# A change to a kernel

A Trainium2 kernel in Tile. Each change is traced through the code before it is run; then its result is given, and at the end why.

## The inputs

From the reference program:

~~~python
D_MODEL = 1024
BATCH = 1
SEQ = 128
DEPTH = 2
DEC_BATCH = 1
DEC_SEQ = 512
PAST_LEN = 128
GRID_W = 64
F_GROUPS = 4
F_GROUP_W = 128
F_W = F_GROUPS * F_GROUP_W
CONV_W = 512
CONV_K = 31
N_HEADS = 8
QK_NOPE = 64
QK_ROPE = 32
V_DIM = 64
QK_DIM = QK_NOPE + QK_ROPE
Q_LORA = 384
KV_LORA = 256
ROPE_BASE = 10000.0
Q_BLOCK = 128
N_BRANCH = 3
IN_COLS = F_W + 2 * CONV_W + Q_LORA + KV_LORA + QK_ROPE
D_FF = 2816
FFN_K = 3
EPS = 1e-6
kernel_name = 'hybrid_fourier_conformer_mla_prefix_dit'
~~~

The reference program's inputs, by name, type and shape:

~~~text
x_prompt: float32 [1, 128, 1024]
x_sample: float32 [1, 512, 1024]
cache_ckv: float32 [1, 2, 128, 256]
cache_krope: float32 [1, 2, 128, 32]
c: float32 [1, 1024]
c_ctx: float32 [1024]
ada_w: float32 [2, 1024, 6144]
ada_b: float32 [2, 6144]
norm1_g: float32 [2, 1024]
norm2_g: float32 [2, 1024]
w_in: float32 [2, 1024, 2208]
w_gate: float32 [2, 1024, 3072]
b_gate: float32 [2, 3072]
w_fourier: float32 [2, 512, 1024]
conv_dw: float32 [2, 31, 512]
conv_dw_b: float32 [2, 512]
conv_ln_g: float32 [2, 512]
conv_ln_b: float32 [2, 512]
w_conv_out: float32 [2, 512, 1024]
q_norm_g: float32 [2, 384]
w_q_up: float32 [2, 384, 768]
kv_norm_g: float32 [2, 256]
w_kv_up: float32 [2, 256, 1024]
qk_q_g: float32 [2, 96]
qk_k_g: float32 [2, 96]
w_mla_out: float32 [2, 512, 1024]
w_out: float32 [2, 1024, 1024]
ffn_up: float32 [2, 1024, 5632]
ffn_dw: float32 [2, 3, 5632]
ffn_dw_b: float32 [2, 5632]
ffn_down: float32 [2, 2816, 1024]
~~~

## The kernel

This version passes the check below. Parts that the changes do not touch are left out, as marked.

~~~python
# ... lines 1 to 5 stand in the diff
from concourse import mybir
from concourse.masks import make_identity
F32 = mybir.dt.float32
F32R = mybir.dt.float32r
AF = mybir.ActivationFunctionType
ALU = mybir.AluOpType
AX = mybir.AxisListType
DEPTH = 2
D = 1024
NT = 640
# ... lines 16 to 29 left out
PF_SIZES = [
    ("ada_b", 48), ("n1g", 8), ("n2g", 8), ("bg", 24), ("cdw", 124), ("cdb", 4), ("lng", 4), ("lnb", 4),
    ("qng", 3), ("kvng", 2), ("fdw", 132), ("fdb", 44), ("gq", 96), ("gk", 96),
]
PF = {}
_o = 0
for _n, _w in PF_SIZES:
    PF[_n] = (_o, _w)
    _o += _w
# ... lines 39 to 55 stand in the diff
        for m in range(3):
            kmajor("ql", l, m, 8, 128)
        for h in range(2):
            for k in range(2):
                plan.append((("kvu", l, h, k), 512, True))
# ... lines 61 to 68 stand in the diff
        for m in range(4):
            kmajor("f", l, m, 8, 128)
        for h in range(2):
            for kind in ("SC", "CS")[h]:
                plan.append(((kind, l, 0, h), 516, True))
# ... lines 74 to 94 stand in the diff
            j0 += n
    return plan
def load_groups(plan):
    groups = []
    cur, w = [], 0
    for i, (key, width, split) in enumerate(plan):
        if cur and (w + width > LOAD or plan[cur[0]][2] != split):
            groups.append((cur, w))
            cur, w = [], 0
        cur.append(i)
        w += width
    groups.append((cur, w))
    return groups
class Stream:
    def __init__(self, tc, pool, ws, look):
        self.tc, self.nc, self.pool, self.ws = tc, tc.nc, pool, ws
        self.plan = stream_plan()
        self.groups = load_groups(self.plan)
        self.where = {}
        off = 0
        for gi, (members, w) in enumerate(self.groups):
            c = 0
            for i in members:
                self.where[i] = (gi, c)
                c += self.plan[i][1]
        self.offs = []
        off = 0
        for members, w in self.groups:
            self.offs.append(off)
# ... lines 124 to 133 left out
            t = self.pool.tile([128, LOAD], F32, tag="raw", name=f"raw{self.next_load}", bufs=3)
# ... lines 135 to 140 left out
    def _ready_to(self, i):
        nc = self.nc
        while self.next_ready <= i and self.next_ready < len(self.plan):
# ... lines 144 to 146 left out
            key, w, split = self.plan[j]
            raw = self.loaded[gi]
            if split:
                hi = self.pool.tile([128, CH], F32R, tag="whi", name=f"whi{j}")
                lo = self.pool.tile([128, CH], F32R, tag="wlo", name=f"wlo{j}")
                nc.scalar.copy(hi[:, :w], raw[:, c : c + w])
# ... lines 153 to 159 left out
    def get(self, *key):
        assert self.plan[self.pos][0] == key, (self.plan[self.pos][0], key)
# ... lines 162 to 164 left out
        last = i
        while last + 1 < len(self.plan) and last < i + self.look and self.plan[last + 1][2]:
            last += 1
        self._ready_to(last)
        return self.ready.pop(i)
class Kern:
    def __init__(self, tc, ctx, A, O):
        self.tc, self.nc, self.ctx, self.A, self.O = tc, tc.nc, ctx, A, O
        nc = self.nc
        E = ctx.enter_context
        self.cst = E(tc.tile_pool(name="cst", bufs=1))
        self.lay = E(tc.tile_pool(name="lay", bufs=1))
# ... lines 177 to 183 stand in the diff
    def nm(self, s):
# ... lines 185 to 191 stand in the diff
        return self.tc.tile_pool(name=self.nm(name), bufs=bufs, side="left", reuse_waits="tile")
    def xt(self, w=NT, dt=F32, name="x"):
        return self.xp.tile([128, NT], dt, tag="x", name=self.nm(name))
    @staticmethod
    def v2(p, n=320):
        return p.rearrange("p (a b) -> p a b", a=2)[:, :, :n]
    @staticmethod
    def halves(t):
        return t.rearrange("p (a b) -> p a b", a=2)
    def setup(self):
# ... lines 202 to 205 left out
        for k in range(KT):
            t = self.xt()
            nc.sync.dma_start(out=t, in_=A["xT"][:, k, :])
            self.x.append(t)
        self.ident = c.tile([128, 128], F32, name="ident")
        make_identity(nc, self.ident)
# ... lines 212 to 215 left out
        self.pf = c.tile([128, DEPTH, NPF], F32, name="pf")
# ... lines 217 to 221 left out
        th = c.tile([128, 8, 2], F32, name="cth")
        nc.scalar.activation(th, cc, AF.Tanh, scale=0.5)
        nc.vector.scalar_tensor_tensor(th, th, 1.0, cc, op0=ALU.add, op1=ALU.mult)
        self.cpad = c.tile([128, 8, 32], F32, name="cpad")
        nc.gpsimd.memset(self.cpad, 0.0)
        nc.vector.tensor_scalar(self.cpad[:, :, 0:2], th, 0.5, None, op0=ALU.mult)
    def par(self, l, name):
# ... lines 229 to 239 stand in the diff
                nc.tensor.matmul(
# ... lines 241 to 249 stand in the diff
        dst = self.mods[l][:, g * 16 : (g + 1) * 16, :].rearrange("p (j b) v -> p j b v", j=4)
# ... lines 251 to 256 stand in the diff
        t = tmp("rt")
        pv = self.v2(p, w)
        yv, tv = self.halves(y), self.halves(t)
        nc.scalar.activation(yv, pv, AF.Ln, scale=1.0 / n, bias=self.eps[:, 0:1])
        nc.scalar.activation(yv, yv, AF.Exp, scale=-0.5)
        nc.vector.scalar_tensor_tensor(tv, yv, -0.5 / n, yv, op0=ALU.mult, op1=ALU.mult)
        nc.vector.scalar_tensor_tensor(tv, pv, n * EPS, tv, op0=ALU.add, op1=ALU.mult)
        nc.vector.scalar_tensor_tensor(yv, tv, 1.5, yv, op0=ALU.add, op1=ALU.mult)
        return y
    def rstd_small(self, pool, ss, n, shape, tag):
        nc = self.nc
        y = pool.tile(shape, F32, tag=tag + "y", name=self.nm(tag + "y"))
        t = pool.tile(shape, F32, tag=tag + "t", name=self.nm(tag + "t"))
        nc.scalar.activation(y, ss, AF.Ln, scale=1.0 / n, bias=self.eps[:, 0:1])
        nc.scalar.activation(y, y, AF.Exp, scale=-0.5)
        nc.vector.scalar_tensor_tensor(t, y, -0.5 / n, y, op0=ALU.mult, op1=ALU.mult)
        nc.vector.scalar_tensor_tensor(t, ss, n * EPS, t, op0=ALU.add, op1=ALU.mult)
        nc.vector.scalar_tensor_tensor(y, t, 1.5, y, op0=ALU.add, op1=ALU.mult)
# ... lines 275 to 281 left out
    def sumsq(self, tmp, tiles):
        nc = self.nc
        acc = tmp("sqa")
        for k, t in enumerate(tiles):
            if k == 0:
                nc.scalar.activation(acc, t, AF.Square)
            else:
                s = tmp("sq")
                nc.scalar.activation(s, t, AF.Square)
                nc.vector.tensor_tensor(acc, acc, s, op=ALU.add)
        return acc
    def norm(self, l, which, padded):
        nc = self.nc
        base = 0 if which == 1 else 24
        with self.rpool("nrm") as pool:
            def tmp(n):
                return pool.tile([128, NT], F32, tag="nt", name=self.nm(n), bufs=6)
            acc = self.sumsq(tmp, self.x)
            p = self.psum()
            self.colsum(p, acc)
            rs = self.rstd_big(tmp, p, D)
            Am = self.lay.tile([128, 8, 2], F32, tag=f"A{which}", name=self.nm("A"))
            md = self.mods[l]
            g = self.par(l, "n1g" if which == 1 else "n2g").unsqueeze(2).to_broadcast([128, 8, 2])
            nc.vector.scalar_tensor_tensor(Am, md[:, base + 8 : base + 16, :], 1.0, g, op0=ALU.add, op1=ALU.mult)
            hh, hl = [], []
            segs = ((0, 512, 0), (512, 128, 1))
            for k in range(KT):
                a = self.hp.tile([128, 644], F32R, tag="hh", name=self.nm("hh"))
                b = self.hp.tile([128, 644], F32R, tag="hl", name=self.nm("hl"))
                if padded:
                    for z in (a, b):
                        for c0, c1 in ((0, 1), (513, 514), (642, 644)):
                            nc.gpsimd.memset(z[:, c0:c1].bitcast(F32), 0.0)
                t = tmp("nt")
                for o, n, v in segs:
                    q = o + (0 if not padded else (1 if v == 0 else 2))
                    B = md[:, base + k, v : v + 1]
                    nc.vector.scalar_tensor_tensor(
                        t[:, o : o + n], self.x[k][:, o : o + n], Am[:, k, v : v + 1], rs[:, o : o + n],
                        op0=ALU.mult, op1=ALU.mult,
                    )
                    nc.scalar.activation(a[:, q : q + n], t[:, o : o + n], AF.Identity, bias=B)
                    nc.vector.scalar_tensor_tensor(
                        b[:, q : q + n], t[:, o : o + n], B, a[:, q : q + n].bitcast(F32),
                        op0=ALU.add, op1=ALU.subtract,
                    )
                hh.append(a)
                hl.append(b)
        return hh, hl
    def mm3(self, outs, wh, wl, xh, xl, start, stop):
        nc = self.nc
        for i, (w, x) in enumerate(((wh, xh), (wh, xl), (wl, xh))):
# ... lines 335 to 345 left out
                    outs, wh[:, k * M : (k + 1) * M], wl[:, k * M : (k + 1) * M], xh[kk], xl[kk],
                    start and kk == 0, stop and kk == n - 1,
                )
    def split(self, hi, lo, src):
        self.nc.scalar.copy(hi, src)
        self.nc.vector.tensor_tensor(lo, src, hi.bitcast(F32), op=ALU.subtract)
    def layer(self, l):
# ... lines 353 to 360 stand in the diff
                nc.sync.dma_start(out=xd[:, k, :], in_=self.x[k])
            xsrc = xd
# ... lines 363 to 372 stand in the diff
    def attention(self, l, h):
        nc, A, O = self.nc, self.A, self.O
        hh, hl = h
        def xtmp(n):
            return self.xt(name=n)
        gq = self.lay.tile([128, 96], F32, tag="gq", name=self.nm("gq"))
        pgq, pgk = self.par(l, "gq"), self.par(l, "gk")
        sc = 1.0 / math.sqrt(96.0)
        nc.vector.scalar_tensor_tensor(gq[:, 0:64], pgq[:, 0:64], sc, pgk[:, 0:64], op0=ALU.mult, op1=ALU.mult)
        nc.vector.tensor_scalar(gq[:, 64:96], pgq[:, 64:96], sc, None, op0=ALU.mult)
        with self.rpool("qkv") as qv:
# ... lines 384 to 390 stand in the diff
                ca = pp.tile([128, 2, 128], F32, name=self.nm("ca"))
                nc.sync.dma_start(out=ca, in_=A["cckv"][:, l])
                nc.sync.dma_start(out=krt[:, 4, :], in_=A["ckr"][:, l])
                for k in range(2):
                    self.split(ckh[k][:, 512:640], ckl[k][:, 512:640], ca[:, k, :])
                raw = []
                acc = self.xt(name="sqa")
                for m in range(2):
                    p = self.psum()
                    self.gemm(p, l, "kv", m, hh, hl)
                    r = self.xt(name="kvraw")
                    nc.scalar.copy(self.halves(r), self.v2(p))
                    if m == 0:
                        nc.scalar.activation(self.halves(acc), self.v2(p), AF.Square)
                    else:
                        s = self.xt(name="sq")
                        nc.scalar.activation(self.halves(s), self.v2(p), AF.Square)
                        nc.vector.tensor_tensor(acc, acc, s, op=ALU.add)
                    raw.append(r)
                p = self.psum()
# ... lines 411 to 413 left out
                for k in range(2):
                    r = raw[k]
                    nc.vector.scalar_tensor_tensor(r, r, g[:, k : k + 1], rs, op0=ALU.mult, op1=ALU.mult)
                    for o, q, n in ((0, 0, 512), (512, 640, 128)):
                        self.split(ckh[k][:, q : q + n], ckl[k][:, q : q + n], r[:, o : o + n])
                    nc.sync.dma_start(out=O["ckvT"][:, l, k, :], in_=r[:, 512:640])
                p = self.psum()
                self.gemm(p, l, "kr", 0, hh, hl, M=32)
                kr = pp.tile([32, NT], F32, name=self.nm("kr"))
                nc.scalar.copy(self.halves(kr), self.v2(p)[0:32])
                p = self.psum()
                for i in range(5):
                    nc.tensor.transpose(p[:, i * 32 : (i + 1) * 32], kr[:, i * 128 : (i + 1) * 128], self.ident[0:32, 0:32])
                nc.scalar.copy(krt[:, 0:4, :], p[:, 0:128].rearrange("p (i c) -> p i c", i=4))
                nc.scalar.copy(krt[:, 5, :], p[:, 128:160])
                nc.sync.dma_start(out=O["kr"][:, l], in_=krt[:, 5, :])
                ksq = pp.tile([128, 6, 32], F32, name=self.nm("ksq"))
                nc.scalar.activation(ksq, krt, AF.Square)
                kss = pp.tile([128, 6], F32, name=self.nm("kss"))
                nc.vector.tensor_reduce(kss, ksq, axis=AX.X, op=ALU.add)
# ... lines 434 to 465 left out
                for hf in range(2):
                    w = [self.st.get("kvu", l, hf, k) for k in range(2)]
                    for i in range(6):
                        p = self.psum()
                        ts_ = slice(i * 128, (i + 1) * 128)
# ... lines 471 to 477 left out
                        pv = p[:, 0:512].rearrange("p (h c) -> p h c", h=4)
# ... lines 479 to 494 left out
                    nc.vector.tensor_tensor(ssv, ssv, kss.unsqueeze(2).to_broadcast([128, 6, 4]), op=ALU.add)
                    rk = self.rstd_small(pp, ssv, 96, [128, 6, 4], "rk")
                    for i in range(6):
                        kd = kn[i][:, 4 * hf : 4 * hf + 4, :]
                        nc.vector.tensor_tensor(
                            kd[:, :, 0:64], kd[:, :, 0:64], rk[:, i, :].unsqueeze(2).to_broadcast([128, 4, 64]), op=ALU.mult
                        )
                        nc.vector.tensor_tensor(
                            kd[:, :, 64:96], kg[:, i, :].unsqueeze(1).to_broadcast([128, 4, 32]),
                            rk[:, i, :].unsqueeze(2).to_broadcast([128, 4, 32]), op=ALU.mult,
                        )
                for hf in range(2):
                    w = [self.st.get("qu", l, hf, k) for k in range(3)]
                    for i in range(5):
                        p = self.psum()
                        ts_ = slice(i * 128, (i + 1) * 128)
                        for k in range(3):
                            wh, wl = w[k][0][:, 0:384], w[k][1][:, 0:384]
                            ah, al = qlh[k][:, ts_], qll[k][:, ts_]
                            for j, (a, b) in enumerate(((ah, wh), (ah, wl), (al, wh))):
# ... lines 515 to 517 left out
                        pv = p[:, 0:384].rearrange("p (h c) -> p h c", h=4)
                        sq = pp.tile([128, 4, 96], F32, tag="qsq", name=self.nm("qsq"), bufs=1)
                        nc.scalar.activation(sq, pv, AF.Square)
                        ss = pp.tile([128, 4], F32, tag="qss", name=self.nm("qss"), bufs=2)
                        nc.vector.tensor_reduce(ss, sq, axis=AX.X, op=ALU.add)
                        rq = self.rstd_small(pp, ss, 96, [128, 4], "rq")
                        qd = qn[i][:, 4 * hf : 4 * hf + 4, :]
                        nc.vector.tensor_tensor(qd, pv, rq.unsqueeze(2).to_broadcast([128, 4, 96]), op=ALU.mult)
                        nc.vector.tensor_tensor(qd, qd, gq.unsqueeze(1).to_broadcast([128, 4, 96]), op=ALU.mult)
                        if i < 4:
                            qr = qd[:, :, 64:96]
                            t = pp.tile([128, 4, 32], F32, tag="qrt", name=self.nm("qrt"), bufs=2)
                            rp = self.rope[:, i, :].unsqueeze(1)
                            nc.vector.tensor_tensor(
                                t[:, :, 0:16], qr[:, :, 16:32], rp[:, :, 32:48].to_broadcast([128, 4, 16]), op=ALU.mult
                            )
                            nc.vector.tensor_tensor(
                                t[:, :, 16:32], qr[:, :, 0:16], rp[:, :, 48:64].to_broadcast([128, 4, 16]), op=ALU.mult
# ... lines 536 to 621 stand in the diff
        cb = self.par(l, "cdb")
        acc = []
        for m in range(4):
            a = mp.tile([128, UCW], F32, tag="cacc", name=self.nm("cacc"), bufs=4)
            for t in range(NTAP):
                ws = w[:, m * NTAP + t : m * NTAP + t + 1]
                if t == 0:
                    nc.vector.tensor_scalar(a, up[m][:, 0:UCW], ws, cb[:, m : m + 1], op0=ALU.mult, op1=ALU.add)
                else:
                    nc.vector.scalar_tensor_tensor(a, up[m][:, t : t + UCW], ws, a, op0=ALU.mult, op1=ALU.add)
                yield
            acc.append(a)
# ... lines 634 to 636 left out
        nc.vector.tensor_tensor(s, acc[0], acc[1], op=ALU.add)
        nc.vector.tensor_tensor(s, s, acc[2], op=ALU.add)
        nc.vector.tensor_tensor(s, s, acc[3], op=ALU.add)
        p = self.psum()
        self.colsum(p, s, UCW // 2)
        mu = tmp("cmu")
        nc.scalar.activation(self.halves(mu), self.v2(p, UCW // 2), AF.Copy, scale=1.0 / 512)
        yield
# ... lines 645 to 647 left out
        p = self.psum()
        self.colsum(p, sq, UCW // 2)
        rs = self.rstd_big(tmp, p, 512, UCW // 2)
        yield
        gh = self.lay.tile([128, 8], F32, tag="gh", name=self.nm("gh"))
        o0 = PF["lng"][0]
        nc.vector.tensor_scalar(gh, self.pf[:, l, o0 : o0 + 8], 0.5, None, op0=ALU.mult)
        for m in range(4):
            z = acc[m]
            nc.vector.scalar_tensor_tensor(z, z, gh[:, m : m + 1], rs, op0=ALU.mult, op1=ALU.mult)
            th = tmp("cth")
            nc.scalar.activation(th, z, AF.Tanh, bias=gh[:, 4 + m : 5 + m])
            nc.scalar.activation(z, z, AF.Identity, bias=gh[:, 4 + m : 5 + m])
            nc.vector.scalar_tensor_tensor(z, th, 1.0, z, op0=ALU.add, op1=ALU.mult)
            for o, q, n in ((0, 0, 512), (527, 512, 128)):
                self.split(U[0][m][:, q : q + n], U[1][m][:, q : q + n], z[:, o : o + n])
            yield
    def mixers(self, l, h, oT, xsrc):
        nc, tc = self.nc, self.tc
# ... lines 667 to 674 stand in the diff
            def b640(n):
                return [r640("b", F32R, 16) for _ in range(n)]
            U = (b640(4), b640(4))
            up = []
            cp = ctx.enter_context(self.rpool("cnv"))
            for m in range(4):
                u = cp.tile([128, UPW], F32, tag="up", name=self.nm("up"), bufs=5)
                for c0, c1 in ((0, 15), (527, 542), (670, 686)):
                    nc.gpsimd.memset(u[:, c0:c1], 0.0)
                p = self.psum()
                self.gemm(p, l, "g", m, hh, hl)
                th = r640("gt", F32, 2)
                nc.scalar.activation(self.halves(th), self.v2(p), AF.Sigmoid)
                p = self.psum()
                self.gemm(p, l, "a", m, hh, hl)
                for pc, tc_, n, uc in ((0, 0, 320, 15), (512, 320, 192, 335), (704, 512, 128, 542)):
                    nc.vector.tensor_tensor(u[:, uc : uc + n], th[:, tc_ : tc_ + n], p[:, pc : pc + n], op=ALU.mult)
                up.append(u)
            bg = self.conv_gen(l, cp, up, U)
            def fill(n):
                for _ in range(n):
                    next(bg, None)
            yh, yl = b640(4), b640(4)
# ... lines 698 to 707 stand in the diff
                x = []
                for k in range(KT):
                    t = self.xt()
                    nc.sync.dma_start(out=t, in_=xsrc[:, k, :])
                    x.append(t)
                self.x = x
# ... lines 714 to 720 stand in the diff
                with self.rpool("mm") as mm:
                    mh, ml = [], []
                    for m in range(8):
                        mh.append(mm.tile([128, NT], F32R, tag="mh", name=self.nm("mh"), bufs=8))
                        ml.append(mm.tile([128, NT], F32R, tag="ml", name=self.nm("ml"), bufs=8))
# ... lines 726 to 731 stand in the diff
                        self.addx(m, p, g1h, ((0, 0, 320, 0), (512, 320, 192, 0), (704, 512, 128, 1)))
    def addx(self, m, p, g, segs):
        for pc, xc, n, v in segs:
            xs = self.x[m][:, xc : xc + n]
            self.nc.vector.scalar_tensor_tensor(
                xs, p[:, pc : pc + n], g[:, m, v : v + 1], xs, op0=ALU.mult, op1=ALU.add
            )
    def gate(self, l, r640, gk, wk, m, hh, hl, yh, yl, bias, out):
        nc = self.nc
        p = self.psum()
        self.gemm(p, l, gk, m, hh, hl)
        th = r640("gt", F32, 2)
        nc.scalar.activation(self.halves(th), self.v2(p), AF.Tanh, scale=0.5, bias=bias)
        p = self.psum()
# ... lines 746 to 748 left out
        nc.vector.scalar_tensor_tensor(
            self.halves(out), self.halves(th), 1.0, self.v2(p), op0=ALU.add, op1=ALU.mult
        )
        return out
    def fourier(self, l, fo, hh, hl, yh, yl, r640, fill):
        nc = self.nc
        fT = []
        for m in range(4):
            p = self.psum()
            self.gemm(p, l, "f", m, hh, hl)
            t = fo.tile([128, NT], F32, tag="fT", name=self.nm("fT"), bufs=4)
            nc.scalar.copy(self.halves(t), self.v2(p))
            fT.append(t)
# ... lines 762 to 765 left out
        def pview(p):
            return self.v2(p, 260).rearrange("p r (g c) -> p r g c", g=2)
        R = self.tb[:, 0:130]
        for i in range(5):
            p = self.psum()
# ... lines 771 to 781 left out
            else:
                tp = fo.tile([128, 520], F32, tag="tp", name=self.nm("tp"))
                nc.scalar.copy(tview(tp), pview(p))
        def wcols(t, pr, kind):
            o, n = {"P": (0, 128), "Q": (128, 128), "K": (256, 2)}[kind]
            return t[:, pr * 260 + o : pr * 260 + o + n]
        ps = [self.psum() for _ in range(2)]
        for hf in range(2):
            for kind in ("SC", "CS")[hf]:
                wh, wl = self.st.get(kind, l, 0, hf)
                for pr in range(2):
                    for i2 in range(2):
                        i = 2 * hf + i2
                        r = slice(i2 * 258, (i2 + 1) * 258)
                        for j, (a, b) in enumerate(((Th, wh), (Th, wl), (Tl, wh))):
                            first = hf == 0 and i2 == 0 and j == 0
                            fin = hf == 1 and i2 == 1 and j == 2
                            if kind == "S":
                                nc.tensor.matmul(
                                    ps[pr][:, 512:770], lhsT=wcols(a[i], pr, "Q"), rhs=b[:, r], start=first, stop=fin
                                )
                            else:
                                nc.tensor.matmul(
                                    ps[pr][0:2, 512:770], lhsT=wcols(a[i], pr, "K"), rhs=b[:, r], start=False, stop=False
                                )
                                nc.tensor.matmul(
                                    ps[pr][:, 0:258], lhsT=wcols(a[i], pr, "P"), rhs=b[:, r], start=first, stop=fin
                                )
        for pr in range(2):
            pq = self.psum()
            Cp, Sp = self.tb[:, 130:196], self.tb[:, 196:262]
            nc.tensor.matmul(pq[:, 0:66], lhsT=wcols(tp, pr, "P"), rhs=Cp, start=True, stop=True)
            nc.tensor.matmul(pq[:, 512:578], lhsT=wcols(tp, pr, "Q"), rhs=Sp, start=True, stop=True)
            nc.tensor.matmul(pq[0:2, 512:578], lhsT=wcols(tp, pr, "K"), rhs=Cp, start=False, stop=True, skip_group_check=True)
            ym = self.xt(name="ym")
            yp = self.xt(name="yp")
            for src, o, L in ((ps[pr], 0, 512), (pq, 512, 128)):
                hw = L // 2 + 1
                pc = r640("gt", F32, 2)
                nc.scalar.copy(pc[:, 0:hw], src[:, 0:hw])
                nc.vector.tensor_tensor(ym[:, o : o + hw], pc[:, 0:hw], src[:, 512 : 512 + hw], op=ALU.subtract)
                nc.vector.tensor_tensor(yp[:, o : o + hw], pc[:, 0:hw], src[:, 512 : 512 + hw], op=ALU.add)
                for d, s in ((ym, yp), (yp, ym)):
                    nc.scalar.copy(d[:, o + hw : o + L], s[:, o + hw - 2 : o : -1])
                    nc.scalar.copy(d[0:2, o + hw : o + L], d[0:2, o + hw - 2 : o : -1])
# ... lines 827 to 837 stand in the diff
        with self.rpool("ffn") as fp:
            j0 = 0
            for part, n in enumerate(PARTS):
                act = []
                for j in range(j0, j0 + n):
                    tt = []
                    for s, kind in enumerate(("upa", "upb")):
                        jj = s * NFF + j
                        p = self.psum()
                        self.gemm(p, l, kind, j, hh, hl, outs=[(p[:, 0:322], 0, 322), (p[:, 512:834], 322, 644)])
                        raw = fp.tile([128, 644], F32, tag="fr", name=self.nm("fr"), bufs=2)
                        nc.scalar.copy(self.halves(raw), self.v2(p, 322))
                        t = fp.tile([128, 644], F32, tag="ft", name=self.nm("ft"), bufs=3)
                        nc.scalar.activation(
                            self.halves(t), self.v2(p, 322), AF.Identity,
                            scale=w[:, 3 * jj + 1 : 3 * jj + 2], bias=fb[:, jj : jj + 1],
                        )
                        for tap, o in ((0, 0), (2, 2)):
                            nc.vector.scalar_tensor_tensor(
                                t[:, 1:643], raw[:, o : o + 642], w[:, 3 * jj + tap : 3 * jj + tap + 1], t[:, 1:643],
                                op0=ALU.mult, op1=ALU.add,
                            )
                        tt.append(t)
                    th = fp.tile([128, 644], F32, tag="fh", name=self.nm("fh"), bufs=2)
                    c = slice(1, 643)
                    nc.scalar.activation(th[:, c], tt[0][:, c], AF.Tanh, scale=0.5)
                    nc.vector.scalar_tensor_tensor(th[:, c], th[:, c], 1.0, tt[0][:, c], op0=ALU.add, op1=ALU.mult)
                    nc.vector.tensor_tensor(th[:, c], th[:, c], tt[1][:, c], op=ALU.mult)
                    a = fp.tile([128, 644], F32R, tag="ah", name=self.nm("ah"), bufs=16)
# ... lines 867 to 872 stand in the diff
                    for q in range(2):
                        wh, wl = self.st.get("dn", l, m, part, q)
                        cnt = 4 if q == 0 else n - 4
                        for k in range(cnt):
                            kk = 4 * q + k
                            self.mm3(
# ... lines 879 to 883 left out
def build(tc, A, O):
    with ExitStack() as ctx:
        K = Kern(tc, ctx, A, O)
        K.setup()
        for l in range(DEPTH):
            K.layer(l)
def fourier_rows():
    rows = []
    for pr in range(2):
        for sign in range(2):
            for j in range(64):
                for g in range(2):
                    b = (2 * pr + g) * 128
                    rows.append(b + (j if sign == 0 else (64 if j == 0 else 128 - j)))
    return np.array(rows)
def tables():
# ... lines 900 to 914 left out
    tb = np.concatenate([R, Cp, Sp], axis=1).astype(np.float32)
# ... lines 916 to 927 left out
def pack(inp):
    f = np.float32
    I = {k: np.asarray(v) for k, v in inp.items()}
# ... lines 931 to 966 left out
    def chunk(key):
# ... lines 968 to 997 left out
        if k == "dn":
            part, q = key[3], key[4]
# ... lines 1000 to 1003 left out
    plan = stream_plan()
# ... lines 1005 to 1043 left out
~~~

## The check

Each version is built for the chip and then run in the instruction-level simulator with its race detector on. The run must end, and the outputs must be finite and agree with the reference within bounds. A version can fail by a data race, a semaphore race, a deadlock, NaN or inf, wrong values, a read of memory that it has not written, or a refusal by the build. The simulator fills memory that was never written with NaN and refuses most reads of bytes that still belong to an earlier tile. Tile gives a tile its slot at its first write; tiles of one tag take their slots in the order in which the code first writes them, while other ready work may be reordered; a deadlock over slots is found when the kernel is built.

## Change 1, to the kernel above

~~~diff
--- before.py
+++ after.py
@@ -1,5 +1,6 @@
 import math
-from contextlib import ExitStack
+from contextlib import ExitStack, contextmanager
+from itertools import chain
 import numpy as np
 import concourse.bass as bass
 import concourse.tile as tile
@@ -39,17 +40,17 @@
 NPF = _o
 def stream_plan():
     plan = []
-    def ada(l, g):
-        for k in range(8):
-            for h in range(4):
-                plan.append((("ada", l, g, k, h), 512, False))
+    def ada(l, g, k):
+        for h in range(4):
+            plan.append((("ada", l, g, k, h), 512, False))
     def kmajor(kind, l, m, n, width):
         half = n // 2 if n * width > CH else n
         for h in range(n // half if n % half == 0 else 1):
             plan.append(((kind, l, m, h), half * width, True))
     for l in range(DEPTH):
         if l == 0:
-            ada(l, 0)
+            for k in range(8):
+                ada(l, 0, k)
         for m in range(2):
             kmajor("kv", l, m, 8, 128)
         kmajor("kr", l, 0, 8, 32)
@@ -61,8 +62,6 @@
         for h in range(2):
             for k in range(3):
                 plan.append((("qu", l, h, k), 384, True))
-        ada(l, 1)
-        ada(l, 2)
         for m in range(4):
             kmajor("g", l, m, 8, 128)
             kmajor("a", l, m, 8, 128)
@@ -74,21 +73,23 @@
         for m in range(8):
             kmajor("gf", l, m, 8, 128)
             plan.append((("wf", l, m, 0), 512, True))
+            ada(l, 1, m)
         for m in range(8):
             kmajor("ga", l, m, 8, 128)
             plan.append((("wa", l, m, 0), 512, True))
+            ada(l, 2, m)
         for m in range(8):
             kmajor("gc", l, m, 8, 128)
             plan.append((("wc", l, m, 0), 512, True))
         for m in range(8):
             kmajor("wo", l, m, 8, 128)
-        if l + 1 < DEPTH:
-            ada(l + 1, 0)
         j0 = 0
         for p, n in enumerate(PARTS):
             for j in range(j0, j0 + n):
                 kmajor("upa", l, j, 8, 128)
                 kmajor("upb", l, j, 8, 128)
+                if l + 1 < DEPTH and j < 8:
+                    ada(l + 1, 0, j)
             for m in range(8):
                 plan.append((("dn", l, m, p, 0), 512, True))
                 plan.append((("dn", l, m, p, 1), (n - 4) * 128, True))
@@ -177,7 +178,7 @@
         self.stg = E(tc.tile_pool(name="stg", bufs=4))
         self.hp = E(tc.tile_pool(name="hp", bufs=8))
         self.xp = E(tc.tile_pool(name="xp", bufs=8))
-        self.ps = E(tc.tile_pool(name="ps", bufs=4, space=bass.MemoryType.PSUM))
+        self.ps = None
         self.dram = E(tc.tile_pool(name="dram", bufs=1, space=bass.MemoryType.DRAM))
         self.n = 0
         self.st = Stream(tc, self.stg, A["ws"], 2)
@@ -185,7 +186,16 @@
         self.n += 1
         return f"{s}_{self.n}"
     def psum(self):
-        return self.ps.tile([128, 1024], F32, tag="ps", name=self.nm("ps"))
+        return self.ps.tile([128, 1024], F32, tag="ps", name=self.nm("ps"), bufs=self.nbig)
+    def psum1(self):
+        return self.ps.tile([128, 512], F32, tag="ps1", name=self.nm("ps1"), bufs=8 - 2 * self.nbig)
+    @contextmanager
+    def psums(self, nbig):
+        old = (self.ps, getattr(self, "nbig", 0))
+        with self.tc.tile_pool(name=self.nm("psp"), bufs=1, space=bass.MemoryType.PSUM, reuse_waits="tile") as p:
+            self.ps, self.nbig = p, nbig
+            yield
+        self.ps, self.nbig = old
     def rpool(self, name, bufs=1):
         return self.tc.tile_pool(name=self.nm(name), bufs=bufs, side="right", reuse_waits="tile")
     def lpool(self, name, bufs=1):
@@ -229,11 +239,14 @@
         o, w = PF[name]
         return self.pf[:, l, o : o + w]
     def ada_group(self, l, g):
+        for _ in self.ada_gen(l, g):
+            pass
+    def ada_gen(self, l, g):
         nc = self.nc
         if g == 0:
             self.mods = getattr(self, "mods", {})
             self.mods[l] = self.cst.tile([128, 48, 2], F32, name=f"mod{l}")
-        p = self.psum()
+        p = self.psum1()
         for k in range(8):
             for j in range(4):
                 w = self.st.get("ada", l, g, k, j)
@@ -241,9 +254,10 @@
                     p[32 * j : 32 * j + 32, 0:512], lhsT=self.cpad[:, k, :], rhs=w,
                     start=(k == 0), stop=(k == 7),
                 )
+            yield
         sb = self.lay.tile([128, 512], F32, tag="adasb", name=self.nm("adasb"))
         nc.scalar.copy(sb, p[:, 0:512])
-        q = self.psum()
+        q = self.psum1()
         for b in range(4):
             nc.tensor.transpose(q[:, b * 128 : (b + 1) * 128], sb[:, b * 128 : (b + 1) * 128], self.ident)
         src = q[:, 0:512].rearrange("p (b j v) -> p j b v", b=4, j=4)[:, :, :, 0:2]
@@ -251,6 +265,7 @@
         ab = self.par(l, "ada_b")[:, g * 16 : (g + 1) * 16]
         abv = ab.rearrange("p (j b) -> p j b", j=4).unsqueeze(3).to_broadcast([128, 4, 4, 2])
         nc.vector.tensor_tensor(dst, src, abv, op=ALU.add)
+        yield
     def rstd_big(self, tmp, p, n, w=320):
         nc = self.nc
         y = tmp("rs")
@@ -353,8 +368,11 @@
         nc, tc, A, O = self.nc, self.tc, self.A, self.O
         last = l == DEPTH - 1
         if l == 0:
-            self.ada_group(0, 0)
-        h = self.norm(l, 1, False)
+            with self.psums(3):
+                self.ada_group(0, 0)
+                h = self.norm(l, 1, False)
+        else:
+            h = self.hnext
         if l > 0:
             xd = self.dram.tile([128, KT, NT], F32, name=f"xd{l}")
             for k in range(KT):
@@ -363,10 +381,14 @@
         else:
             xsrc = A["xT"]
         oT = self.attention(l, h)
-        self.ada_group(l, 1)
-        self.ada_group(l, 2)
-        m = self.mixers(l, h, oT, xsrc)
-        self.ffn(l)
+        with self.psums(3):
+            self.mixers(l, h, oT, xsrc)
+            h2 = self.norm(l, 2, True)
+        with self.psums(3):
+            self.ffn(l, h2)
+        if not last:
+            with self.psums(4):
+                self.hnext = self.norm(l + 1, 1, False)
         if last:
             for k in range(KT):
                 nc.sync.dma_start(out=O["yT"][:, k, :], in_=self.x[k])
@@ -384,7 +406,7 @@
             qn = [qv.tile([128, 8, 96], F32, name=self.nm("qn")) for i in range(5)]
             kn = [qv.tile([128, 8, 96], F32, name=self.nm("kn")) for i in range(6)]
             vv = [qv.tile([128, 4, 256], F32R, name=self.nm("vv")) for i in range(6)]
-            with self.rpool("prep") as pp:
+            with self.psums(4), self.rpool("prep") as pp:
                 ckh = [pp.tile([128, 768], F32R, name=self.nm("ckh")) for _ in range(2)]
                 ckl = [pp.tile([128, 768], F32R, name=self.nm("ckl")) for _ in range(2)]
                 krt = pp.tile([128, 6, 32], F32, name=self.nm("krt"))
@@ -536,86 +558,133 @@
                             )
                             nc.vector.tensor_tensor(qr, qr, rp[:, :, 0:32].to_broadcast([128, 4, 32]), op=ALU.mult)
                             nc.vector.tensor_tensor(qr, qr, t, op=ALU.add)
-            oT = [self.xt(name="oT") for _ in range(4)]
-            with self.rpool("att") as at:
-                for hd in range(8):
-                    self.head(at, hd, qn, kn, vv, oT)
+            oT = self.attend(qn, kn, vv)
         return oT
-    def head(self, at, hd, qn, kn, vv, oT):
-        nc = self.nc
-        odd = hd % 2
-        pq = self.psum()
-        for i in range(5):
-            nc.tensor.transpose(pq[0:96, i * 128 : (i + 1) * 128], qn[i][:, hd, :], self.ident)
-        qh = at.tile([96, NT], F32R, tag="qh", name=self.nm("qh"), bufs=2)
-        ql = at.tile([96, NT], F32R, tag="ql", name=self.nm("ql"), bufs=2)
-        self.split(qh, ql, pq[0:96, 0:640])
-        pk = self.psum()
-        for i in range(6):
-            nc.tensor.transpose(pk[0:96, i * 128 : (i + 1) * 128], kn[i][:, hd, :], self.ident)
-        kh = at.tile([96, 768], F32R, tag="kh", name=self.nm("kh"), bufs=2)
-        kl = at.tile([96, 768], F32R, tag="kl", name=self.nm("kl"), bufs=2)
-        self.split(kh, kl, pk[0:96, 0:768])
-        def softmax(src, shape):
-            mx = at.tile([128, 1], F32, tag="mx", name=self.nm("mx"), bufs=4)
-            nc.vector.tensor_reduce(mx, src, axis=AX.XY if len(shape) == 2 else AX.X, op=ALU.max, negate=True)
-            n = int(np.prod(shape))
-            P = self.xt(name="P")
-            sm = at.tile([128, 1], F32, tag="sm", name=self.nm("sm"), bufs=4)
-            dst = P[:, 0:n] if len(shape) == 1 else P.rearrange("p (a b) -> p a b", a=2)
-            nc.scalar.activation(dst, src, AF.Exp, bias=mx[:, 0:1], accum_out=sm[:, 0:1])
-            rc = at.tile([128, 1], F32, tag="rc", name=self.nm("rc"), bufs=4)
-            nc.vector.reciprocal(rc, sm)
-            nc.gpsimd.tensor_scalar(P[:, 0:n], P[:, 0:n], rc[:, 0:1], 1.0, op0=ALU.mult, op1=ALU.mult)
-            return P
-        def evac(po, n, o0):
-            t = at.tile([128, 256], F32, tag="ot", name=self.nm("ot"), bufs=1)
-            a, b = (slice(64, 128), slice(0, 64)) if odd else (slice(0, 64), slice(64, 128))
-            nc.scalar.copy(t[a, 0:n], po[b, 0:n])
-            return t[a], po[a], a
-        dst = oT[hd // 2]
-        for pr in range(2):
-            ph = at.tile([128, 5, 256], F32R, tag="ph", name=self.nm("ph"), bufs=2)
-            pl = at.tile([128, 5, 256], F32R, tag="pl", name=self.nm("pl"), bufs=2)
-            for u in range(2):
-                i = 2 * pr + u
-                p = self.psum()
-                ts_ = slice(i * 128, (i + 1) * 128)
-                for j, (a, b) in enumerate(((qh, kh), (qh, kl), (ql, kh))):
-                    for c in range(2):
+    def attend(self, qn, kn, vv):
+        nc = self.nc
+        oT = [self.xt(name="oT") for _ in range(4)]
+        with self.psums(2), self.rpool("att") as at:
+            def T(t):
+                return t.rearrange("p (a b) -> p a b", a=2)
+            qk, Ps, po = {}, {}, {}
+            def tp_q(hd):
+                qh = at.tile([96, NT], F32R, tag="qh", name=self.nm("qh"), bufs=2)
+                ql = at.tile([96, NT], F32R, tag="ql", name=self.nm("ql"), bufs=2)
+                p = self.psum1()
+                for i in range(4):
+                    nc.tensor.transpose(p[0:96, i * 128 : (i + 1) * 128], qn[i][:, hd, :], self.ident)
+                self.split(qh[:, 0:512], ql[:, 0:512], p[0:96, :])
+                qk[hd] = [qh, ql]
+            def tp_k(hd):
+                kh = at.tile([96, 768], F32R, tag="kh", name=self.nm("kh"), bufs=2)
+                kl = at.tile([96, 768], F32R, tag="kl", name=self.nm("kl"), bufs=2)
+                p = self.psum1()
+                for i in range(4):
+                    nc.tensor.transpose(p[0:96, i * 128 : (i + 1) * 128], kn[i][:, hd, :], self.ident)
+                self.split(kh[:, 0:512], kl[:, 0:512], p[0:96, :])
+                qk[hd] += [kh, kl]
+            def tp_r(hd):
+                qh, ql, kh, kl = qk[hd]
+                p = self.psum1()
+                for i, src in enumerate((kn[4], kn[5], qn[4])):
+                    nc.tensor.transpose(p[0:96, i * 128 : (i + 1) * 128], src[:, hd, :], self.ident)
+                self.split(kh[:, 512:768], kl[:, 512:768], p[0:96, 0:256])
+                self.split(qh[:, 512:640], ql[:, 512:640], p[0:96, 256:384])
+            def softmax(src, n):
+                mx = at.tile([128, 1], F32, tag="mx", name=self.nm("mx"), bufs=4)
+                nc.vector.tensor_reduce(mx, src, axis=AX.XY if n == NT else AX.X, op=ALU.max, negate=True)
+                if n < NT:
+                    P = at.tile([128, 128], F32, tag="P1", name=self.nm("P"), bufs=2)
+                else:
+                    self.alt = not self.alt
+                    P = at.tile([128, NT], F32, tag="P", name=self.nm("P"), bufs=4) if self.alt else self.xt(name="P")
+                sm = at.tile([128, 1], F32, tag="sm", name=self.nm("sm"), bufs=4)
+                dst = P[:, 0:n] if n < NT else self.halves(P)
+                nc.scalar.activation(dst, src, AF.Exp, bias=mx[:, 0:1], accum_out=sm[:, 0:1])
+                rc = at.tile([128, 1], F32, tag="rc", name=self.nm("rc"), bufs=4)
+                nc.vector.reciprocal(rc, sm)
+                nc.gpsimd.tensor_scalar(P[:, 0:n], P[:, 0:n], rc[:, 0:1], 1.0, op0=ALU.mult, op1=ALU.mult)
+                return P
+            def score(hd, i):
+                qh, ql, kh, kl = qk[hd]
+                if i < 4:
+                    p = self.psum()
+                    for j, (a, b) in enumerate(((qh, kh), (qh, kl), (ql, kh))):
+                        for c in range(2):
+                            nc.tensor.matmul(
+                                p[:, c * 512 : c * 512 + 320], lhsT=a[:, i * 128 : (i + 1) * 128],
+                                rhs=b[:, c * 320 : c * 320 + 320], start=(j == 0), stop=(j == 2),
+                            )
+                    Ps[hd, i] = softmax(self.v2(p), NT)
+                else:
+                    p = self.psum1()
+                    for j, (a, b) in enumerate(((qh, kh), (qh, kl), (ql, kh))):
                         nc.tensor.matmul(
-                            p[:, c * 512 : c * 512 + 320], lhsT=a[:, ts_], rhs=b[:, c * 320 : c * 320 + 320],
-                            start=(j == 0), stop=(j == 2),
+                            p[:, 0:256], lhsT=a[:, 512:640], rhs=b[:, 512:768], start=(j == 0), stop=(j == 2)
                         )
-                P = softmax(self.v2(p), (2, 320))
-                pt = self.psum()
-                for b in range(5):
-                    nc.tensor.transpose(pt[:, b * 128 : (b + 1) * 128], P[:, b * 128 : (b + 1) * 128], self.ident)
-                self.split(
-                    ph[:, :, u * 128 : (u + 1) * 128], pl[:, :, u * 128 : (u + 1) * 128],
-                    pt[:, 0:640].rearrange("p (b q) -> p b q", b=5),
-                )
-            po = self.psum()
-            for b in range(5):
+                    Ps[hd, i] = softmax(p[:, 128:256], 128)
+            pts = {}
+            def ptr(hd, b):
+                pt = self.psum1()
+                if b < 5:
+                    for i in range(4):
+                        nc.tensor.transpose(
+                            pt[:, i * 128 : (i + 1) * 128], Ps[hd, i][:, b * 128 : (b + 1) * 128], self.ident
+                        )
+                    ph = at.tile([128, 512], F32R, tag="ph", name=self.nm("ph"), bufs=2)
+                    pl = at.tile([128, 512], F32R, tag="pl", name=self.nm("pl"), bufs=2)
+                    self.split(ph, pl, pt)
+                    pts[hd, b] = (ph, pl)
+                else:
+                    nc.tensor.transpose(pt[:, 0:128], Ps[hd, 4][:, 0:128], self.ident)
+                    pp_ = at.tile([128, 256], F32R, tag="pp", name=self.nm("pp"), bufs=1)
+                    self.split(pp_[:, 0:128], pp_[:, 128:256], pt[:, 0:128])
+                    pts[hd, b] = pp_
+            def pv(hd, b):
+                odd = hd % 2
                 v = vv[b][:, hd // 2, odd * 128 : odd * 128 + 128]
-                nc.tensor.matmul(po[:, 0:256], lhsT=v, rhs=ph[:, b, :], start=(b == 0), stop=False)
-                nc.tensor.matmul(po[:, 0:256], lhsT=v, rhs=pl[:, b, :], start=False, stop=(b == 4))
-            t, o, a = evac(po, 256, pr * 256)
-            nc.vector.tensor_tensor(dst[a, pr * 256 : (pr + 1) * 256], o[:, 0:256], t, op=ALU.add)
-        p = self.psum()
-        for j, (a, b) in enumerate(((qh, kh), (qh, kl), (ql, kh))):
-            nc.tensor.matmul(p[:, 0:256], lhsT=a[:, 512:640], rhs=b[:, 512:768], start=(j == 0), stop=(j == 2))
-        P = softmax(p[:, 128:256], (128,))
-        pt = self.psum()
-        nc.tensor.transpose(pt[:, 0:128], P[:, 0:128], self.ident)
-        pp_ = at.tile([128, 256], F32R, tag="pp", name=self.nm("pp"), bufs=1)
-        self.split(pp_[:, 0:128], pp_[:, 128:256], pt[:, 0:128])
-        po = self.psum()
-        v = vv[5][:, hd // 2, odd * 128 : odd * 128 + 128]
-        nc.tensor.matmul(po[:, 0:256], lhsT=v, rhs=pp_, start=True, stop=True)
-        t, o, a = evac(po, 256, 512)
-        nc.vector.tensor_tensor(t, o[:, 0:256], t, op=ALU.add)
-        nc.vector.tensor_tensor(dst[a, 512:640], t[:, 0:128], t[:, 128:256], op=ALU.add)
+                if b < 5:
+                    if b == 0:
+                        po[hd] = self.psum1()
+                    for j, r in enumerate(pts[hd, b]):
+                        nc.tensor.matmul(po[hd], lhsT=v, rhs=r, start=(b == 0 and j == 0), stop=(b == 4 and j == 1))
+                else:
+                    po[hd, 5] = self.psum1()
+                    nc.tensor.matmul(po[hd, 5][:, 0:256], lhsT=v, rhs=pts[hd, b], start=True, stop=True)
+            def evac(hd, samp):
+                odd = hd % 2
+                a, c = (slice(64, 128), slice(0, 64)) if odd else (slice(0, 64), slice(64, 128))
+                dst = oT[hd // 2]
+                t = at.tile([128, 512], F32, tag="ot", name=self.nm("ot"), bufs=1)
+                if samp:
+                    p = po[hd]
+                    nc.scalar.copy(t[a], p[c])
+                    nc.vector.tensor_tensor(dst[a, 0:512], p[a], t[a], op=ALU.add)
+                else:
+                    p = po[hd, 5]
+                    nc.scalar.copy(t[a, 0:256], p[c, 0:256])
+                    nc.vector.tensor_tensor(t[a, 0:256], p[a, 0:256], t[a, 0:256], op=ALU.add)
+                    nc.vector.tensor_tensor(dst[a, 512:640], t[a, 0:128], t[a, 128:256], op=ALU.add)
+            self.alt = False
+            for hd in range(2):
+                tp_q(hd)
+                tp_k(hd)
+                tp_r(hd)
+            for i in range(5):
+                score(0, i)
+            for hd in range(8):
+                for i in range(6):
+                    if hd < 7 and i < 5:
+                        score(hd + 1, i)
+                    ptr(hd, i)
+                    if i > 0:
+                        pv(hd, i - 1)
+                    if hd < 6 and i in (1, 3, 5):
+                        (tp_q, tp_k, tp_r)[i // 2](hd + 2)
+                pv(hd, 5)
+                evac(hd, True)
+                evac(hd, False)
+        return oT
     def conv_gen(self, l, mp, up, U):
         nc = self.nc
         w = self.par(l, "cdw")
@@ -667,8 +736,6 @@
         hh, hl = h
         bgh = self.lay.tile([128, 24], F32, tag="bgh", name=self.nm("bgh"))
         nc.vector.tensor_scalar(bgh, self.par(l, "bg"), 0.5, None, op0=ALU.mult)
-        g1h = self.lay.tile([128, 8, 2], F32, tag="g1h", name=self.nm("g1h"))
-        nc.vector.tensor_scalar(g1h, self.mods[l][:, 16:24, :], 0.5, None, op0=ALU.mult)
         with self.rpool("mix") as mp, ExitStack() as ctx:
             def r640(tag, dt=F32, bufs=1):
                 return mp.tile([128, NT], dt, tag=tag, name=self.nm(tag), bufs=bufs)
@@ -698,10 +765,13 @@
             with self.lpool("fo") as fo:
                 self.fourier(l, fo, hh, hl, yh, yl, r640, fill)
             with self.lpool("m1") as lp:
+                ad = chain(self.ada_gen(l, 1), self.ada_gen(l, 2))
                 m1 = [lp.tile([128, NT], F32, tag="m1", name=self.nm("m1"), bufs=8) for _ in range(8)]
                 for m in range(8):
                     self.gate(l, r640, "gf", "wf", m, hh, hl, yh, yl, bgh[:, m : m + 1], m1[m])
+                    next(ad)
                     fill(13)
+                next(ad)
                 oh, ol = b640(4), b640(4)
                 for k in range(4):
                     self.split(oh[k], ol[k], oT[k])
@@ -714,7 +784,9 @@
                 for m in range(8):
                     t = self.gate(l, r640, "ga", "wa", m, hh, hl, oh, ol, bgh[:, 16 + m : 17 + m], None)
                     nc.vector.tensor_tensor(m1[m], m1[m], t, op=ALU.add)
+                    next(ad)
                     fill(2)
+                next(ad)
                 for _ in bg:
                     pass
                 ctx.close()
@@ -726,6 +798,8 @@
                         t = self.gate(l, r640, "gc", "wc", m, hh, hl, U[0], U[1], bgh[:, 8 + m : 9 + m], None)
                         nc.vector.tensor_tensor(m1[m], m1[m], t, op=ALU.add)
                         self.split(mh[m], ml[m], m1[m])
+                    g1h = self.lay.tile([128, 8, 2], F32, tag="g1h", name=self.nm("g1h"))
+                    nc.vector.tensor_scalar(g1h, self.mods[l][:, 16:24, :], 0.5, None, op0=ALU.mult)
                     for m in range(8):
                         p = self.psum()
                         self.gemm(p, l, "wo", m, mh, ml)
@@ -827,11 +901,10 @@
             self.split(yh[2 * pr], yl[2 * pr], ym)
             self.split(yh[2 * pr + 1], yl[2 * pr + 1], yp)
             fill(6)
-    def ffn(self, l):
-        nc = self.nc
-        hh, hl = self.norm(l, 2, True)
-        if l + 1 < DEPTH:
-            self.ada_group(l + 1, 0)
+    def ffn(self, l, h2):
+        nc = self.nc
+        hh, hl = h2
+        bg = self.ada_gen(l + 1, 0) if l + 1 < DEPTH else iter(())
         g2h = self.lay.tile([128, 8, 2], F32, tag="g2h", name=self.nm("g2h"))
         nc.vector.tensor_scalar(g2h, self.mods[l][:, 40:48, :], 0.5, None, op0=ALU.mult)
         w, fb = self.par(l, "fdw"), self.par(l, "fdb")
@@ -867,6 +940,10 @@
                     b = fp.tile([128, 644], F32R, tag="al", name=self.nm("al"), bufs=16)
                     self.split(a[:, c], b[:, c], th[:, c])
                     act.append((a, b))
+                    if part == 0:
+                        next(bg, None)
+                if part == 0:
+                    next(bg, None)
                 for m in range(8):
                     p = self.psum()
                     outs = [(p[:, 0:320], 1, 321), (p[:, 512:834], 321, 643)]
~~~

### Trace

1. Hunks in order.
 - Imports: `contextmanager`, `chain`.
 - `stream_plan`: `ada(l, g, k)` now emits four chunks. Group 1 goes behind each `wf` m, group 2 behind each `wa` m, the next layer's group 0 behind `upb` for `j < 8`.
 - `self.ps = None`; `psum` (tag `ps`, two banks), `psum1` (tag `ps1`, one bank) and the `psums(nbig)` context.
 - `ada_gen`: generator form, accumulator and transpose output from `psum1`.
 - `layer`: PSUM pools per phase; norm 2 and the next norm 1 hoisted; `hnext`.
 - Prep runs under `psums(4)`; `head` is replaced by `attend` under `psums(2)`, with tags `qh ql kh kl mx sm rc P P1 ph pl pp ot` and xp tag `x`.
 - `mixers`: `g1h` moved later, `next(ad)` added. `ffn`: takes `h2`, and `next(bg, None)` in part 0.

2. PSUM totals. `ps` holds nbig tiles of 4096 B and `ps1` holds 8 − 2·nbig of 2048 B. The sums are 3·2+2 = 8 banks, 2·2+4 = 8, and 4·2+0 = 8. The Trainium skill gives 8 banks of 2 KiB per partition, so each pool fits exactly. Are two such pools ever open together? `attention` is called outside any `psums`; prep's context closes before `attend`; mixers with norm 2, ffn, and the next norm are separate `with` blocks. None nest. Under `psums(4)` a `psum1` call would ask for zero buffers, but the printed prep lines and `norm` call only `psum`, and `ada_gen` runs only under `psums(3)`.

3. Is `psum` used while `self.ps` is None? `norm` for layer 0 is inside `psums(3)`; gemms in attention are inside prep; mixers and ffn are wrapped. The printed setup lines use no PSUM. Closed for the printed lines.

4. Three big slots instead of four. `fourier` holds `ps[0]`, `ps[1]` and takes `pq`: three live. At pr=1 the new `pq` needs the slot of `ps[0]` or of the old `pq`, whose readers (copies and adds into `ym`, `yp`) were emitted at pr=0. `fill(6)` comes after them, and `conv_gen` reads each `p` before its yield: `mu` reads the colsum, `rstd_big` reads the other. So at fill time at most `ps[1]` plus one is live. `gate` needs two. No hold cycle over three slots.

5. Plan against consumption in mixers. m=0: `gf`, `wf`, then `next(ad)` runs k=0 and gets `("ada", l, 1, 0, 0..3)`; the plan places `ada(l, 1, m)` right there. m=4 takes k=4, m=7 takes k=7. The extra `next(ad)` resumes past the loop, copies, transposes and adds into `mods`, then yields. In the `ga` loop the first `next(ad)` ends generator 1 and starts generator 2 at k=0, matching `ada(l, 2, m)`. Calls: 8+1+8+1 = 18; yields: 9+9 = 18. No StopIteration and no skipped write to `mods`.

6. ffn. `next(bg, None)` runs once per j of part 0, and once more to finish. The plan emits for `j < 8` in any part. These agree if the first part has 8 blocks. `PARTS` is left out. The `dn` code has 4 and n−4 blocks per chunk, and `ah` has 16 buffers, which fits parts of up to 8; the value itself is not printed, so a residue remains. With 8, k=0..7 follow `upb` of j=0..7 and the finish falls before `dn`, without stream reads.

7. Stream slots with finer interleaving. The lookahead loop stops at a non-split chunk, but from the last ada chunk it may prepare two following split chunks, and so start a load before that ada matmul is emitted. Could `raw` (3 slots) deadlock? The matmul depends only on its own loaded tile and `cpad`, not on the later load, so it can still run and release. The same boundary between ada and split chunks existed earlier in the plan, and at such a boundary `whi`/`wlo` have four slots against at most three prepared at a time. The load lines are left out; nothing printed closes a cycle.

8. Ada accumulator. `p` stays open over eight yields in its own one-bank tile, with quadrants `32 * j`. The Trainium skill's PSUM page says a `first_mm` clears bits for the bank and the quadrants written; each j owns a quadrant with `start=(k == 0)`, and other matmuls write other banks. Slots of `ps1`: p, q, p, q over 2, each old p already read by `adasb`. Closed.

9. Who writes `mods` before each read? Norm 1 reads 0:16 (group 0), `g1h` reads 16:24 (group 1; now emitted after both groups), norm 2 reads 24:40, `g2h` reads 40:48. Group 2 covers 32:48 and is finished before `bg` is drained. `hnext` reads `mods[1]` after ffn part 0. The `hh`/`hl` pool keeps eight slots, and each norm is emitted after the last gemm reading the former set. `xd` is stored after `hnext` was computed but before attention reuses xp slots.

10. `attend` transposes. `tp_q` fills columns 0:512 of one bank from qn[0..3]; `tp_r` puts kn[4], kn[5], qn[4] at 0, 128, 256, copied to kh 512:768 and qh 512:640. Widths 256 and 128 match, and kh block order equals the old six-block order. `qh` slot reuse: `tp_q(hd+2)` in iteration hd takes the slot of head hd, whose scores were emitted in iteration hd−1 (head 0: before the loop). `tp_r` for hd+2 falls at i=5, before `score(hd+2, 0)` in iteration hd+1. Closed.

11. P tiles. `alt` flips per full score: at-P, x, at-P, x per head. Live heads hd and hd+1 need 4 at-P (bufs=4) and 4 x. At hd=6: oT[0..2] plus 4 is 7; `evac(6)` adds oT[3], total at most 8 of 8 slots even before head 6 is released. At hd=7: 4+2. `P1` has 2 for heads hd and hd+1; `ptr(hd, 5)` reads before `score(hd+2, 4)`. Does `oT` take slots early? Slots come at first write, in `evac`. Closed.

12. ps1 in `attend`: `po[hd]` held from `pv(hd, 0)` to `evac`; the other three slots carry transient tiles. `ph` third use (i=2) waits for `pv(hd, 0)`, emitted at i=1. `pp` bufs=1 is read by `pv(hd, 5)` before the next head. `ps` with two slots: each score is read by reduce and Exp only. No cycle.

13. Arithmetic. `ptr` builds [keys, 512 queries] for block b; `pv` accumulates ph and pl for five blocks, start at b=0, j=0, stop at b=4, j=1, N=512, the allowed limit for one bank. `evac` adds p[a] and the shifted p[c], even and odd halves as before; query columns 0:512 line up. The i=4 path takes columns 128:256 (kn[5]) and sums the hi and lo halves. VectorE sees one PSUM input per add.

14. att space, apart from the unchanged `mx`, `sm` and `rc`: 10240 + 12288 + 10240 (P) + 1024 (P1) + 8192 (ph, pl) + 1024 + 2048 = 45056 B; the old pool was 10240 + 12288 + 20480 + 1024 + 1024 = 45056 B. No growth.

15. Weighing. No fault follows from the printed lines. The riskiest new access is the xp slot at `evac(6)`, closed by the count of 8 in step 11; the remaining doubt is the unprinted `PARTS` and the stream's load lines. Forecast: the version should pass.

Verdict before the run: it passes the check (chance of passing: 84 in 100).

### Result

The version passed the check.

## Why change 1 passed

A near version deadlocked:

~~~text
DeadlockException: Deadlock detected!
Tile ps1_896_7126 (needed by I-7129, InstMatmult from kernel.py::253) is waiting for a slot of tag 'ps1' of pool 'psp_884'.
Tile raw131_7277 (needed by I-7278, InstDMACopy from kernel.py::137) is waiting for a slot of tag 'raw' of pool 'stg' (bufs=3); all of that tag's slots are held by raw126_7127, raw127_7131, raw130_7273.
If the tiles on a line above must be live at the same time, raise bufs= for their tag or give some of them another tag.
  line 1115, in kernel: with tile.TileContext(nc) as tc:
~~~

From that version to this one:

~~~diff
--- before.py
+++ after.py
@@ -385,5 +385,5 @@
             self.mixers(l, h, oT, xsrc)
             h2 = self.norm(l, 2, True)
-        with self.psums(4):
+        with self.psums(3):
             self.ffn(l, h2)
         if not last:
@@ -594,7 +594,9 @@
                 mx = at.tile([128, 1], F32, tag="mx", name=self.nm("mx"), bufs=4)
                 nc.vector.tensor_reduce(mx, src, axis=AX.XY if n == NT else AX.X, op=ALU.max, negate=True)
-                P = at.tile([128, NT], F32, tag="P", name=self.nm("P"), bufs=4) if n == NT and self.alt else self.xt(name="P")
-                if n == NT:
+                if n < NT:
+                    P = at.tile([128, 128], F32, tag="P1", name=self.nm("P"), bufs=2)
+                else:
                     self.alt = not self.alt
+                    P = at.tile([128, NT], F32, tag="P", name=self.nm("P"), bufs=4) if self.alt else self.xt(name="P")
                 sm = at.tile([128, 1], F32, tag="sm", name=self.nm("sm"), bufs=4)
                 dst = P[:, 0:n] if n < NT else self.halves(P)
~~~

The easiest place to break is the bank split: `psum1` asks for `bufs=8 - 2 * self.nbig`, so its slot count depends on the enclosing `psums`. In `ffn`, `bg = self.ada_gen(l + 1, 0)` is advanced by `next(bg, None)` during part 0 and takes `p = self.psum1()`, later `q = self.psum1()`. The line that keeps this right is `with self.psums(3):` around `self.ffn(l, h2)`: three two-bank `ps` slots plus two `ps1` slots, 6 + 2 = 8 banks.

The near version had `psums(4)` there, so `8 - 2 * 4` leaves `ps1` no slot. Its message fits: `ps1_896_7126`, needed by an `InstMatmult`, waits for a slot of `ps1` in `psp_884`, and no holder is named. The other differing lines only change where `softmax` takes its `P` tile in `attend`; they touch neither `ps1` nor `raw`. The ada matmul could then never run, so the streamed chunks were not released: `raw131_7277` waits behind `raw126_7127`, `raw127_7131` and `raw130_7273`. Which of these are ada chunks is not printed; that the `raw` wait is a consequence is likely.

The rule comes from the code's slot formula and the message; the 8 banks of 2 KiB come from the Trainium skill's PSUM page. Before the change `ada_group` drew from the shared four-slot `ps` pool through `self.psum()`, which protected it. The other `psums(4)` uses cover prep and `norm`, whose printed lines call only `psum`.

The trace in hindsight. The forecast was right. Step 2 decided it: it noted that "Under `psums(4)` a `psum1` call would ask for zero buffers" and closed this with "`ada_gen` runs only under `psums(3)`"; the near version shows exactly that failure. One sentence of step 7 is too strong: the ada matmul does not depend "only on its own loaded tile and `cpad`", since it also needs a `ps1` slot for its accumulator, and that is the slot the near version lacked. The conclusion of step 7 still holds here, because `psums(3)` leaves two `ps1` slots. Step 6 rested on the left-out `PARTS`, step 7 on the left-out load lines of `Stream`, and steps 2 and 3 spoke only for printed PSUM calls. The pass settles these doubts for the build and the simulated run; no chip run is shown.

To carry over. When a pool's slot count is computed from a phase parameter, evaluate it for every phase and check that every generator advanced inside that phase, not only the code written there, finds at least one slot of each tag it takes.
